# A change to a kernel

A Trainium2 kernel in Tile. Each change is traced through the code before it is run; then its result is given, and at the end why.

## The inputs

From the reference program:

~~~python
D_MODEL = 1024
BATCH = 1
SEQ = 512
DEPTH = 1
EPS = 1e-6
POOL_WINDOWS = (2, 4, 8, 16)
POOL_GROUPS = 4
POOL_WIDTH = D_MODEL // 2
POOL_GROUP_DIM = POOL_WIDTH // POOL_GROUPS
DN_HEADS = 8
DN_HEAD_DIM = 128
DN_WIDTH = DN_HEADS * DN_HEAD_DIM
CONV_WIDTH = 4
CHUNK = 64
PEER_HEADS = 8
N_KEYS = 128
N_EXPERTS = N_KEYS * N_KEYS
PEER_TOPK = 16
PEER_HALF = 128
PEER_QUERY_DIM = 2 * PEER_HALF
PEER_BLOCK = 64
SPLIT_POINTS = (
    POOL_WIDTH,
    POOL_WIDTH + 3 * DN_WIDTH,
    POOL_WIDTH + 4 * DN_WIDTH,
    POOL_WIDTH + 4 * DN_WIDTH + DN_HEADS,
    POOL_WIDTH + 4 * DN_WIDTH + 2 * DN_HEADS,
    POOL_WIDTH + 4 * DN_WIDTH + 2 * DN_HEADS + D_MODEL,
)
IN_COLS = POOL_WIDTH + 4 * DN_WIDTH + 2 * DN_HEADS + 2 * D_MODEL
SSD_HEADS = 16
SSD_HEAD_DIM = 64
SSD_INNER = SSD_HEADS * SSD_HEAD_DIM
SSD_GROUPS = 2
SSD_STATE = 128
SSD_CONV = 4
SSD_SCAN_CHUNK = CHUNK
CONV_DIM = SSD_INNER + 2 * SSD_GROUPS * SSD_STATE
SB_HEADS = 16
SB_HEAD_DIM = 64
SB_BLOCK = 128
def setup_inputs(seed=0):
    out = dict(first_inputs(seed))
    for name, value in second_inputs(seed + 1).items():
        if name != "x":
            out[name + "_2"] = value
    return out
def setup_inputs(seed=0):
    import zlib
    import numpy as np
    out = dict(_drawn_inputs(seed))
    spreads = {}
    factors = {'b_gate_2': 8.0, 'conv_b_2': 3.309}
    for name, (base, spread) in spreads.items():
        noise = np.random.default_rng([zlib.crc32(name.encode()), seed]).standard_normal(out[name].shape)
        drawn = base * np.exp(spread * noise) if base else spread * noise
        out[name] = __import__('jax').numpy.asarray(drawn.astype(out[name].dtype))
    for name, factor in factors.items():
        out[name] = (out[name] * factor).astype(out[name].dtype)
    return out
~~~

## The kernel

This version passes the check below. Parts that the changes do not touch are left out, as marked.

~~~python
from collections import deque
from contextlib import ExitStack
import numpy as np
import concourse.bass as bass
import concourse.tile as tile
from concourse import mybir
F32 = mybir.dt.float32
F32R = mybir.dt.float32r
F16 = mybir.dt.float16
BF = mybir.dt.bfloat16
I32 = mybir.dt.int32
U32 = mybir.dt.uint32
AF = mybir.ActivationFunctionType
OP = mybir.AluOpType
AX = mybir.AxisListType
PSUM = bass.MemoryType.PSUM
DRAM = bass.MemoryType.DRAM
EPS = 1e-6
DEBUG = 0
GS = 2.0 ** 15
S, D = 512, 1024
NT = 4
H1 = 8
TOPK = 16
WINS = (2, 4, 8, 16)
PAIRS = [(a, min(16, 16 // (a + 1))) for a in range(16)]
NCAND = sum(n for _, n in PAIRS)
V_MIX, V_PS, V_CW, V_DNN, V_FFN, V_NPRE = 0, 8, 12, 108, 109, 117
V_CW2, V_CB2, V_BG2, V_SSDN, V_N = 125, 173, 185, 201, 209
R_AL, R_DTB, R_AL2, R_DTB2, R_DSK, R_INV, R_IOTA, R_N = 0, 8, 16, 32, 48, 64, 128, 256
# ... lines 31 to 55 stand in the diff
            return f(*args, **kw)
        return call
class Core:
    def __init__(self, k, nc):
        self.nc = nc
        self.vector, self.scalar = Engine(k, 0, nc.vector, 0.00106), Engine(k, 1, nc.scalar, 0.0009)
    def __getattr__(self, name):
        return getattr(self.nc, name)
class K:
    def __init__(self, tc, ctx, a, plan=None):
        self.tc, self.ctx, self.a = tc, ctx, a
        self.done, self.ready, self.forced = [0.0, 0.0], {}, False
        self.nc = Core(self, tc.nc)
        self.n = 0
# ... lines 70 to 76 stand in the diff
    def nm(self, s):
        self.n += 1
        return f"{s}_{self.n}"
    def dump(self, name, ap):
        if name in self.a:
            self.nc.sync.dma_start(out=self.a[name], in_=ap)
    def spawn(self, gen, delay=0.0, slack=1.5):
        task = [gen, self.t + delay, slack]
        self.bg.append(task)
        return task
    def when(self, t):
        while self.t < t and not self.forced:
            yield t - self.t
    def dve(self, lat=0.2):
        return self.when(self.done[0] + lat)
    def act(self, lat=0.2):
        return self.when(self.done[1] + lat)
    def step(self, task):
        try:
            d = next(task[0])
        except StopIteration:
            self.bg.remove(task)
            return False
        task[1] = max(task[1], self.t - task[2]) + d
        return True
    def pump(self):
# ... lines 103 to 105 left out
        for task in list(self.bg):
            while task[1] <= self.t and self.step(task):
                pass
        self.nest = False
    def drain(self, task):
        nested, self.nest = self.nest, True
        forced, self.forced = self.forced, self.forced or nested
        while task in self.bg:
            if task[1] > self.t and not nested:
                self.t = task[1]
                for o in list(self.bg):
                    if o is not task:
                        while o[1] <= self.t and self.step(o):
                            pass
            if task in self.bg:
                self.step(task)
        self.nest, self.forced = nested, forced
    def until(self, cond):
        while not cond():
            self.t = max(self.t, min(o[1] for o in self.bg))
            self.pump()
    def mm(self, ps, l, r, **kw):
# ... lines 128 to 130 left out
        self.nc.tensor.matmul(ps, l, r, **kw)
# ... lines 132 to 137 left out
    def rsqrt(self, pool, out, v, tag):
        nc = self.nc
        shp = list(v.shape)
        t = pool.tile(shp, F32, name=self.nm("rt"), tag=tag, bufs=2)
# ... lines 142 to 166 left out
    def part(self, i):
# ... lines 168 to 174 left out
        eng = self.nc.vector if self.l_dve(i) else self.nc.gpsimd
        eng.tensor_tensor(l, raw, h.bitcast(F32), OP.subtract)
        self.parts[i] = (h, l)
        self.fetched[i] = None
        if self.more or any(raw is r for r in self.raw2):
            self.raws.append(raw)
# ... lines 181 to 185 left out
    def slab(self, name, *idx):
        i = self.cur
        self.cur += 1
        self.rec.append((name, idx))
# ... lines 190 to 201 left out
        h, l = self.parts.pop(i)
# ... lines 203 to 207 left out
    def mm3(self, ps, terms, mid=None):
# ... lines 209 to 218 left out
    def proj_feat(self, name, idxs, act, consume, bufs=2, mid=None):
# ... lines 220 to 223 left out
        if self.pending:
            feat, self.pending = self.pending, None
# ... lines 226 to 243 left out
        for i in idxs:
            h, l = self.slab(name, i)
            kc, w = h.shape[1], h.shape[2]
            for jj in range(w // 128):
                ps = self.pmm.tile([128, 512], F32, name=self.nm("pf"), tag="mm", bufs=bufs)
                sl = slice(jj * 128, jj * 128 + 128)
# ... lines 250 to 254 left out
    def proj_tok(self, name, i, act, consume, tag=("mm", 2)):
# ... lines 256 to 258 left out
        for hf in range(2):
            h, l = self.slab(name, i, hf)
            for t in range(NT):
                sl = slice(t * 128, t * 128 + 128)
# ... lines 263 to 274 left out
    def norm_feat(self, src, rs, wcol, dh, dl, tag="tp"):
# ... lines 276 to 278 left out
        self.pending = self.feat(src, dh, dl, lambda c: self.vec[:, wcol + c:wcol + c + 1])
# ... lines 280 to 286 left out
    def sumsq_rs(self, src, rs, div, junk):
        nc = self.nc
        ss = self.sm.tile([128, NT], F32, name=self.nm("ss"), tag="ss4", bufs=2)
        for t in range(NT):
            nc.scalar.activation(junk, src[:, t, :], AF.Square, accum_out=ss[:, t:t + 1])
# ... lines 292 to 295 left out
        self.nc.scalar.activation(dst, ps, AF.Tanh, scale=0.5)
# ... lines 297 to 305 left out
    def softplus(self, pool, out, x, tag):
        nc = self.nc
        shp = list(x.shape)
        def T():
            return pool.tile(shp, F32, name=self.nm("sp"), tag=tag + str(T.k), bufs=1)
# ... lines 311 to 366 left out
    def block1_(self):
        nc, a, tc = self.nc, self.a, self.tc
        vec = self.vec
        with ExitStack() as ctx:
# ... lines 371 to 373 left out
            self.dr = ctx.enter_context(tc.tile_pool(name="b1dr", bufs=1, space=DRAM))
# ... lines 375 to 393 left out
            def ba():
                pba = self.pmm.tile([128, NT, 16], F32, name="pba", tag="sc", bufs=4)
                self.ba = self.spawn(self.decay_rates(pba, self.narrow(xn, whl, pba, 4)), 1.0)
            G0 = self.delta_tiles(0)
            zs = big_tile("zs", F32, "E")
            def bg(gi, G):
                return self.spawn(self.delta_bg(gi, G, zs))
            bg0 = self.delta_qk(0, G0, xn, ba, bg)
# ... lines 402 to 410 left out
            def gate_b(i):
# ... lines 412 to 420 left out
                sgs.append(sg)
            self.pool_in(xn)
            self.pool_up(xn, merged, range(0, 4))
            self.drain(bg0)
            G1 = self.delta_tiles(1)
            bg1 = self.delta_qk(1, G1, xn, lambda: None, bg)
# ... lines 427 to 434 left out
            self.drain(bg1)
# ... lines 436 to 454 left out
            def put_h(i):
                def f(t, ps):
# ... lines 457 to 459 left out
                    for k in range(2):
                        nc.scalar.activation(junk, o[:, k, :], AF.Square, accum_out=ss[:, t + k, i:i + 1])
# ... lines 462 to 476 left out
        ps = self.pmm.tile([128, 512], F32, name=self.nm("pn"), tag="sc", bufs=bufs)
# ... lines 478 to 485 left out
    def decay_rates(self, pba, narrow):
# ... lines 487 to 502 left out
        gw = self.wk.tile([128, 512], F32, name="gw", tag="cy", bufs=5)
        gw = gw[:, :NT * (32 + H1)].rearrange("p (n h) -> p n h", n=NT)
        self.widen(gw, g, H1)
        yield from self.dve(0.3)
        gr = sm.tile([128, 512], F32R, name="gr")
        self.decay_rows(gr, gw, H1, 4)
        pg = self.pmm.tile([128, 2, NT * H1], F32, name="pg", tag="sc", bufs=4)
        self.mm(pg[:, 0, :], self.triu, g, start=True, stop=True)
        self.mm(pg[:, 1, :], self.ones, g, start=True, stop=True)
        ng = sm.tile(sh, F32, name="ng")
        nc.scalar.activation(ng, pg[:, 0, :], AF.Copy, scale=-1.0)
        eg = sm.tile(sh, F32, name="eg")
        nc.scalar.activation(eg, pg[:, 0, :], AF.Exp)
        egl = sm.tile(sh, F32, name="egl")
        nc.scalar.activation(egl, pg[:, 1, :], AF.Exp)
        gd = sm.tile(sh, F32, name="gd")
        nc.vector.tensor_tensor(gd, pg[:, 1, :], ng, OP.add)
        edl = sm.tile(sh, F32, name="edl")
        nc.scalar.activation(edl, gd, AF.Exp)
        neg = sm.tile(sh, F32, name="neg")
        nc.vector.tensor_scalar(neg, eg, -1.0, None, op0=OP.mult)
        self.dn.update(beta=beta, gr=gr, ng=ng, eg=eg, neg=neg, egl=egl, edl=edl)
# ... lines 525 to 530 stand in the diff
        for j in (2, 1, 0):
            d = 3 - j
            nc.vector.scalar_tensor_tensor(out=y[:, d:], in0=ps[:, :512 - d], scalar=cw(j), in1=y[:, d:],
                                           op0=OP.mult, op1=OP.add)
        if len(out.shape) > 2:
            y = y.rearrange("p (n t) -> p n t", n=NT)
        def silu():
            yield from self.dve(0.1)
            nc.scalar.activation(out, y, AF.Tanh, scale=0.5)
            yield from self.act(0.1)
            nc.vector.scalar_tensor_tensor(out=out, in0=out, scalar=1.0, in1=y, op0=OP.add, op1=OP.mult)
            yield from self.dve(0.2)
        return silu()
    def pool_in(self, xn):
        nc, a, vec = self.nc, self.a, self.vec
        wk = self.wk
        pw = wk.tile([128, 4, 128], F32, name="pw", tag="pw")
        nc.sync.dma_start(out=pw, in_=a["pool_w_t"])
        yhl = self.big.tile([128, 2, 4, 512], F32R, name="yhl", tag="D")
        yh, yl = self.yhl = yhl[:, 0], yhl[:, 1]
        def pool(gi, xa):
            win = WINS[gi]
# ... lines 553 to 556 left out
            while d < win:
# ... lines 558 to 571 left out
            py = self.pmm.tile([128, 512], F32, name=self.nm("py"), tag="tp", bufs=2)
            self.mm(py, pw[:, gi, :], p, start=True, stop=True)
            self.split(py, yh[:, gi, :], yl[:, gi, :], vec[:, V_PS + gi:V_PS + gi + 1])
        def put_x(gi, ps):
# ... lines 576 to 578 left out
            self.pool_last = self.spawn(pool(gi, xa), 0.5)
        self.proj_feat("w_in_t", range(0, 4), xn, put_x)
    def pool_up(self, xn, merged, blocks):
        nc, wk = self.nc, self.wk
        yh, yl = self.yhl
        for i in blocks:
# ... lines 585 to 591 left out
            if self.pool_last in self.bg:
                self.drain(self.pool_last)
            wpl = self.slab("w_pool_t", i // 2)
            for k, sgk in ((i - 1, sg0), (i, sg)):
                ps = self.pmm.tile([128, 512], F32, name=self.nm("pf"), tag="mm", bufs=2)
                sl = slice((k % 2) * 128, (k % 2) * 128 + 128)
# ... lines 598 to 602 left out
    def delta_tiles(self, gi):
        big, sm = self.big, self.sm
        HG = 4
# ... lines 606 to 612 left out
    def delta_qk(self, gi, g, xn, first, bg):
        nc, wk, sm, dn = self.nc, self.wk, self.sm, self.dn
        h0, HG = 4 * gi, 4
# ... lines 616 to 618 left out
        def late(hh, j, silu):
            yield from silu
            pk = self.pmm.tile([128, NT, 128], F32, name=self.nm("pk"), tag="tp", bufs=2)
            for n in range(NT):
                self.tr(pk[:, n, :], qk[:, hh, n, j, :], self.ident)
            jk = wk.tile([128, 128], F32, name=self.nm("sq"), tag="sq", bufs=1)
            for n in range(NT):
                nc.scalar.activation(jk, pk[:, n, :], AF.Square, accum_out=ss[:, j, n, hh:hh + 1])
            if j == 0:
                nc.vector.tensor_copy(kt[:, :, hh, :], pk)
        tasks = []
        def norms():
            while len(tasks) < 2 * HG or not self.forced and any(task in self.bg for task in tasks):
                yield 0.4
            for task in tasks:
                if task in self.bg:
                    self.drain(task)
            yield from self.act(0.3)
            sse = sm.tile([128, 2, NT, HG], F32, name=self.nm("sse"), tag="sse", bufs=2)
            nc.vector.tensor_scalar(sse, ss, 4 * EPS, None, op0=OP.add)
            rr = sm.tile([128, 2, NT, HG], F32, name=self.nm("rr"), tag="rr", bufs=2)
            self.rsqrt(sm, rr, sse, "rtqk")
            nc.vector.tensor_copy(dn["rq"][:, :, h0:h0 + HG], rr[:, 1])
            nk = sm.tile(sh, F32, name=self.nm("nk"), tag="nk", bufs=2)
            nc.vector.scalar_tensor_tensor(out=nk, in0=rr[:, 0], scalar=0.5, in1=sse[:, 0], op0=OP.mult, op1=OP.mult)
            cc = sm.tile(sh, F32, name=self.nm("cc"), tag="cc", bufs=2)
            nc.vector.tensor_tensor(cc, rr[:, 0], rr[:, 0], OP.mult)
            nc.vector.tensor_tensor(cc, cc, dn["beta"][:, :, h0:h0 + HG], OP.mult)
            g["nk"], g["cc"] = nk, cc
        g["norms"], g["v"] = norms, 0
        for hh in range(HG):
# ... lines 650 to 655 stand in the diff
            if hh == 1:
                task = bg(gi, g)
        return task
    def delta_v(self, gi, g, xn):
        nc, wk = self.nc, self.wk
        h0 = 4 * gi
        vs = g["vs"]
        def late(hh, vt, silu):
            yield from silu
            while "nk" not in g and not self.forced:
                yield 0.4
            pv = self.pmm.tile([128, NT, 128], F32, name=self.nm("pv"), tag="tp", bufs=2)
            for n in range(NT):
                self.tr(pv[:, n, :], vt[:, n * 128:(n + 1) * 128], self.ident)
            nc.vector.tensor_tensor(vs[:, :, hh, :], pv, g["nk"][:, :, hh:hh + 1].to_broadcast([128, NT, 128]),
                                    OP.mult)
# ... lines 672 to 678 stand in the diff
        h0, HG = 4 * gi, 4
        NU = HG * NT
        sh = [128, NT, HG]
        so = sm.tile(sh, F32, name=self.nm("so"), tag="so", bufs=2)
        qk, kt, vs, LT, AT = (g[k] for k in ("qk", "kt", "vs", "LT", "AT"))
        DTs = []
        while self.ba in self.bg:
            yield 0.4
        for hh in range(HG):
            h = h0 + hh
            pd = self.pmm.tile([128, NT, 128], F32, name=self.nm("pd"), tag="sc", bufs=4)
            DT = wk.tile([128, NT, 128], F32, name=self.nm("DT"), tag="DT", bufs=4)
            self.decay(pd, dn["gr"], H1, h, dn["ng"], DT)
            DTs.append(DT)
            yield 3.0
        yield from g["norms"]()
        cc = g["cc"]
        yield from self.act()
        for hh in range(HG):
            DT = DTs[hh]
            for n2 in range(2):
                pp = self.pmm.tile([128, 2, 2, 128], F32, name=self.nm("pp"), tag="sc", bufs=4)
                for i in range(2):
                    n = 2 * n2 + i
                    self.mm(pp[:, i], qk[:, hh, n, 0, :], qk[:, hh, n], start=True, stop=True)
                for i in range(2):
                    n = 2 * n2 + i
                    nc.vector.scalar_tensor_tensor(out=LT[:, hh, n, :], in0=pp[:, i, 0, :], scalar=cc[:, n, hh:hh + 1],
# ... lines 707 to 713 stand in the diff
        d2 = self.dr.tile([4 * NU, 32, 32], F32, name=self.nm("d2"), tag="d2", bufs=1)
# ... lines 715 to 731 stand in the diff
            nc.vector.tensor_tensor(V[:, :nj, m + 1:], V[:, :nj, m + 1:], tmp, OP.subtract)
# ... lines 733 to 739 stand in the diff
            bs = slice(32 * b, 32 * b + 32)
            nc.sync.dma_start(out=Uu[bs, :, bs], in_=d2[b * NU:(b + 1) * NU].rearrange("u j i -> j u i"))
        yield from self.when(self.t + 4.5)
        for b in range(4):
            bs = slice(32 * b, 32 * b + 32)
            nc.vector.transpose(Tc[bs].rearrange("p u i -> p (u i)"), Uu[bs, :, bs])
        yield from self.dve(0.5)
        Zc = wk.tile([128, NU, 32], F32, name=self.nm("Zc"), tag="DT", bufs=4)
        pz = self.pmm.tile([128, NU, 32], F32, name=self.nm("pz"), tag="sc", bufs=4)
        pz2 = self.pmm.tile([128, NU, 32], F32, name=self.nm("pz"), tag="sc", bufs=4)
        for u in range(NU):
# ... lines 751 to 757 stand in the diff
        pz = self.pmm.tile([128, NU, 32], F32, name=self.nm("pz"), tag="sc", bufs=4)
        pz2 = self.pmm.tile([128, NU, 32], F32, name=self.nm("pz"), tag="sc", bufs=4)
        for u in range(NU):
# ... lines 761 to 767 stand in the diff
        T64 = wk.tile([64, NU, 64], F32, name=self.nm("T64"), tag="W")
        Z64 = wk.tile([128, NU, 64], F32, name=self.nm("Z64"), tag="V")
        for u8 in range(2):
            us = slice(8 * u8, 8 * u8 + 8)
            pt = self.pmm.tile([64, 8, 64], F32, name=self.nm("pt64"), tag="sc", bufs=4)
# ... lines 773 to 779 stand in the diff
            pz = self.pmm.tile([128, 8, 64], F32, name=self.nm("pz64"), tag="sc", bufs=4)
# ... lines 781 to 789 stand in the diff
            pz = self.pmm.tile([64, 8, 64], F32, name=self.nm("pw64"), tag="sc", bufs=4)
            for u in range(8):
# ... lines 792 to 800 stand in the diff
        yield from self.act()
        St = wk.tile([128, HG, 128], F32, name=self.nm("St"), tag="St", bufs=1)
        for n in range(NT):
            bank = lambda s, n=n: self.pmm.tile([128, HG, 128], F32, name=self.nm(s), tag="sc", bufs=4)
            b4 = lambda t, n=n: t[:, n, h0:h0 + HG, None].to_broadcast([128, HG, 128])
            R = vs[:, n]
            if n:
                pk = bank("pks")
                for hh in range(HG):
                    self.mm(pk[:, hh, :], qk[:, hh, n, 0, :], St[:, hh, :], start=True, stop=True)
                pq = bank("pqs")
                for hh in range(HG):
                    self.mm(pq[:, hh, :], qk[:, hh, n, 1, :], St[:, hh, :], start=True, stop=True)
                R = wk.tile([128, 512], F32, name=self.nm("R"), tag="R", bufs=1).rearrange("p (h d) -> p h d", h=HG)
                for hh in range(HG):
                    nc.vector.scalar_tensor_tensor(out=R[:, hh, :], in0=pk[:, hh, :],
                                                   scalar=dn["neg"][:, n, h0 + hh:h0 + hh + 1], in1=vs[:, n, hh, :],
                                                   op0=OP.mult, op1=OP.add)
                made = self.done[0] + 0.2
                nc.vector.tensor_tensor(vs[:, n], pq, b4(dn["eg"]), OP.mult)
                yield from self.when(made)
# ... lines 822 to 826 left out
            if n < NT - 1:
# ... lines 828 to 833 left out
                if n:
                    for hh in range(HG):
                        nc.vector.scalar_tensor_tensor(out=St[:, hh, :], in0=St[:, hh, :],
                                                       scalar=dn["egl"][:, n, h0 + hh:h0 + hh + 1], in1=pS[:, hh, :],
                                                       op0=OP.mult, op1=OP.add)
                else:
                    nc.vector.tensor_copy(St, pS)
                made = self.done[0] + 0.2
            else:
                yield from self.dve()
            po = bank("po")
            for hh in range(HG):
                self.mm(po[:, hh, :], AT[:, hh, n, :], w[:, hh, :], start=True, stop=True)
            od = vs[:, n]
            if n:
                nc.vector.tensor_tensor(od, od, po, OP.add)
            else:
                nc.vector.tensor_copy(od, po)
            jk = wk.tile([128, HG, 128], F32, name=self.nm("jk"), tag="cy", bufs=5)
            nc.vector.tensor_tensor(jk, od, od, OP.mult)
            nc.vector.tensor_reduce(out=so[:, n, :], in_=jk, axis=AX.X, op=OP.add)
            yield from self.when(made)
        rq = dn["rq"][:, :, h0:h0 + HG]
        s2 = sm.tile(sh, F32, name=self.nm("s2o"), tag="s2o", bufs=2)
        nc.vector.scalar_tensor_tensor(out=s2, in0=rq, scalar=1.0 / 128, in1=rq, op0=OP.mult, op1=OP.mult)
        nc.vector.tensor_tensor(so, so, s2, OP.mult)
        nc.vector.tensor_scalar(so, so, 1.0 / 128, EPS, op0=OP.mult, op1=OP.add)
# ... lines 861 to 873 stand in the diff
            nc.vector.scalar_tensor_tensor(out=zs[:, h0 + hh, :], in0=ps, scalar=self.vec[:, V_DNN:V_DNN + 1],
                                           in1=zs[:, h0 + hh, :], op0=OP.mult, op1=OP.mult)
        yield 0.1
    def peer(self):
        with self.tc.tile_pool(name="peersm", bufs=1) as self.sm:
            self.peer_()
    def peer_(self):
        nc, a, tc, sm, big = self.nc, self.a, self.tc, self.sm, self.big
        h = self.h
        NE = 128
        ND = S - 128
        with ExitStack() as ctx:
            wk = self.wk = ctx.enter_context(tc.tile_pool(name="pwk", bufs=1))
            dr = ctx.enter_context(tc.tile_pool(name="pdr", bufs=1, space=DRAM))
            Gd = dr.tile([ND // 32, 128, 128, 32], F32, name="Gd")
            Ad = dr.tile([NE // 4, 128, 4, ND], F32, name="Ad")
            pmain = ctx.enter_context(tc.tile_pool(name="pps", bufs=1, space=PSUM))
            self.pmm = pmain
            ctx2 = ExitStack()
            self.ptp = ctx2.enter_context(tc.tile_pool(name="pps1", bufs=1, space=PSUM))
            hn = self.hn
            wf = big.tile([128, D], F32, name="wf", tag="A")
# ... lines 896 to 903 left out
            self.pending = self.feat(hn, hnh, hnl, lambda c: self.vec[:, V_FFN + c:V_FFN + c + 1], self.ptp)
# ... lines 905 to 914 left out
            qs, made, gather = [], [], []
# ... lines 916 to 922 left out
            def selects():
                ready = deque()
                for hh in range(H1):
                    while len(made) < 2 * hh + 2:
                        yield 0.5
                    if not ready:
                        yield from self.when(made[2 * hh + 1])
                        ready.append(scores(hh))
                        yield 1.5
                    sc = ready.popleft()
                    for t in range(NT):
# ... lines 934 to 937 left out
                        if t == 0:
                            yield from self.route(0, hh)
                            if hh == 0:
                                gather.append(self.spawn(self.gather(hn), slack=30.0))
                        if t == 2 and len(made) >= 2 * hh + 4 and made[2 * hh + 3] <= self.t:
                            ready.append(scores(hh + 1))
            def put_q(j, ps):
# ... lines 945 to 951 left out
                made.append(self.done[1] + 0.2)
            sel = self.spawn(selects())
            self.proj_feat("w_q_t", range(16), (hnh, hnl), put_q)
            def chain():
                while sel in self.bg:
# ... lines 957 to 960 left out
            routing = self.spawn(chain())
# ... lines 962 to 978 left out
            while routing in self.bg and n0 <= NE - 4:
                stage()
            self.drain(routing)
            if DEBUG: print("n0", n0, self.t, self.done, self.ngather)
# ... lines 983 to 1002 left out
            def up(i, whl, then=None):
                uh, ul = self.slab("up_t", i)
                wh, wl = whl
                for t in range(3):
                    sl = slice(t * 128, t * 128 + 128)
# ... lines 1008 to 1049 left out
            for _ in range(3):
                pend.append(staged())
                up(*pend.pop(0))
            for i in range(n0, NE):
# ... lines 1054 to 1056 left out
                at = wk.tile([128, ND], F32, name=self.nm("at"), tag="eq", bufs=2)
                nc.scalar.activation(at, ps, AF.Gelu)
                pend.append((i, weigh(at, gf[i // 4][:, :, i % 4, :])))
                up(*pend.pop(0))
                while si < n0 and si * (NE - n0) < (i - n0 + 1) * n0:
                    pend.append(staged())
                    up(*pend.pop(0))
            while si < n0:
                pend.append(staged())
                if si < n0:
                    up(*pend.pop(0))
            *pend, last = pend
            for p in pend:
                up(*p)
            self.drain(gather[0])
# ... lines 1072 to 1078 left out
            up(*last, add)
# ... lines 1080 to 1092 left out
    def route(self, t, head=None):
        nc, wk = self.nc, self.wk
        W = lambda n, shp, dt=F32, b=1: wk.tile(shp, dt, name=self.nm(n), tag=n, bufs=b)
        hs = slice(0, H1) if head is None else slice(head, head + 1)
        heads, nh = range(hs.start, hs.stop), hs.stop - hs.start
        v, ix = self.rv[:, t, :, hs], self.rix[:, t, :, hs]
        src = W("rsrc", [128, 2, 2, 128]).rearrange("p r f (h k) -> p r f h k", h=H1)[:, :, :, hs]
# ... lines 1100 to 1102 left out
        dst = W("cand", [128, 2, H1, NCAND])[:, :, hs]
# ... lines 1104 to 1116 left out
        tv = W("tv", [128, H1, 16])[:, hs]
        pos = W("pos", [128, H1, 16], U32)[:, hs]
        ct = W("ct", [128, 2, NCAND])
# ... lines 1120 to 1122 left out
        if t or not head:
            self.eidg = [W(f"eid{t == 0}", [128, 128], U32), W(f"gate{t == 0}", [128, H1, 16])]
# ... lines 1125 to 1127 left out
        ready = self.done[0] + 0.3
        pf = W("pf", [128, H1, 16])[:, hs]
        nc.vector.tensor_copy(pf, pos)
        ef = W("ef", [128, H1, 16])[:, hs]
        for i in range(nh):
            for k in range(16):
                eq = W("eq", [128, NCAND], b=2)
                nc.vector.scalar_tensor_tensor(out=eq, in0=self.iota[:, 0:NCAND], scalar=pf[:, i, k:k + 1],
                                               in1=cidx[:, i, :], op0=OP.is_equal, op1=OP.mult,
                                               accum_out=ef[:, i, k:k + 1])
                if i == 0 and k == 11:
                    yield from self.when(ready)
                    nc.scalar.activation(gate, gate, AF.Exp)
            yield from self.dve(-1.0)
        gs = W("gs", [128, H1])[:, hs]
# ... lines 1143 to 1149 left out
    def gates(self, t, Gd):
        nc, wk = self.nc, self.wk
        eid, gate = self.eidg
        W = lambda n, shp, dt=F32, b=1: wk.tile(shp, dt, name=self.nm(n), tag=n, bufs=b)
        i12 = W("rsrc", [128, 2, 2, 128])[:, 0]
        iu = W("pos", [128, 128], U32)
# ... lines 1156 to 1160 left out
        ps = self.ptp.tile([128, 4, 128], F32, name=self.nm("pt3"), tag="tp", bufs=2)
# ... lines 1162 to 1164 left out
        T = W("T16", [128, 4, 128], F16)
# ... lines 1166 to 1179 left out
        shp = [128, 128, 8]
        for b in range(4):
            stg = self.big.tile([128, 128, 32], F32, name=self.nm("stg"), tag="DH"[b % 2])
            for s in range(4):
                x, begin = 32 * b + 8 * s, self.t
                col = lambda k: T[:, k, None, x:x + 8].to_broadcast(shp)
                oi = W("eq", [128, 512], F32, 2).bitcast(F16).rearrange("p (i t) -> p i t", t=8)
                o0 = W("oh0", [128, 512], F32, 2).bitcast(F16).rearrange("p (i t) -> p i t", t=8)
                o1 = W("o12", [128, 2, 512], F32, 2).bitcast(F16).rearrange("p k (i t) -> p k i t", t=8)
# ... lines 1189 to 1194 left out
                yield from self.when(begin + self.gpace)
    def gather(self, hn):
        nc, a, wk = self.nc, self.a, self.wk
# ... lines 1198 to 1204 left out
        for hh in range(H1 + 1):
            for k in range(16):
                if hh < H1:
                    items.append((0, 16 * hh + k))
                if hh:
                    items.append((1, 16 * (hh - 1) + k))
        done, nf, self.ngather = [0, 0], 0, 0
        def fetch():
            nonlocal nf
            while (nf < len(items) and items[nf][1] < done[items[nf][0]] + 4
# ... lines 1215 to 1222 left out
        for n, (kind, s) in enumerate(items):
            while nf <= n:
                yield 0.5
                fetch()
            if kind == 0:
                nc.vector.scalar_tensor_tensor(out=hn[:, 3, :], in0=ru[:, s % 4, :], scalar=1.0, in1=hn[:, 0, :],
                                               op0=OP.mult, op1=OP.mult, accum_out=act[:, s:s + 1])
                if s % 16 == 15:
                    sl = slice(s - 15, s + 1)
# ... lines 1232 to 1237 left out
            done[kind] = s + 1
# ... lines 1239 to 1247 left out
        ps = self.pmm.tile([128, 512], F32, name=self.nm("pgr"), tag="sc", bufs=bufs)
# ... lines 1249 to 1263 left out
    def block2_(self):
        nc, a, tc, sm, big = self.nc, self.a, self.tc, self.sm, self.big
        vec = self.vec
        B8 = lambda n, tag, dt=F32: big.tile([128, 8, 512], dt, name=n, tag=tag)
        TK = lambda n, tag, dt=F32: big.tile([128, NT, D], dt, name=n, tag=tag)
        with ExitStack() as ctx:
            wk = self.wk = ctx.enter_context(tc.tile_pool(name="swk", bufs=1))
            self.pmm = ctx.enter_context(tc.tile_pool(name="sps", bufs=1, space=PSUM))
            ws = wk.tile([128, 8, 16], F32, name="ws2", tag="ws")
            nc.sync.dma_start(out=ws, in_=a["w_dt2"])
            xn = self.norms2(B8("x2h", "F", F32R), B8("x2l", "G", F32R), TK("x2s", "D"))
            self.wdt = wk.tile([128, 8, 32], F32R, name="ws2hl", tag="wshl")
            self.bc = wk.tile([128, 4, 512], F32, name="bc", tag="bc")
            self.bt = wk.tile([128, 2, NT, 128], F32, name="bt", tag="bt")
            xt, zt, yt, vt, og = TK("xt", "D"), TK("zt", "A"), TK("yt", "B"), TK("v2t", "H"), B8("og", "C")
            late = None
            def turn(src, dst, copy, silu):
                yield from silu
                pt = self.pmm.tile([128, NT, 128], F32, name=self.nm("ptb"), tag="tp", bufs=2)
                for n in range(NT):
                    self.tr(pt[:, n, :], src[:, n * 128:(n + 1) * 128], self.ident)
                copy(dst, pt)
            def put_bc(j, ps):
                if j == 1:
                    self.split(ws, self.wdt[:, :, 0:16], self.wdt[:, :, 16:32])
# ... lines 1289 to 1295 stand in the diff
                nonlocal late
# ... lines 1297 to 1302 stand in the diff
                self.proj_tok("w_z2_t", i, xn,
                              lambda t, ps, i=i: self.silu2(zt[:, t:t + 2, i * 256:i * 256 + 256], ps))
            for i in range(4):
                self.proj_tok("w_v2_t", i, xn,
                              lambda t, ps, i=i: nc.scalar.copy(vt[:, t:t + 2, i * 256:i * 256 + 256], ps))
            yf = {}
            norm = self.spawn(self.scan_norm(scan, yt, zt, yf, B8))
            self.proj_feat("w_in2_t", range(28, 36), xn, lambda j, ps: self.silu2(og[:, j, :], ps))
            sgs = [self.gate2(xn, 36 + i, i) for i in range(4)]
            self.drain(norm)
            merged = B8("merged2", "B")
            for i in range(8):
                if i >= 4:
                    sgs.append(self.gate2(xn, 36 + i, i))
                self.proj_feat("w_ssd_t", [i], yf["hl"], lambda j, ps, i=i:
                               nc.vector.scalar_tensor_tensor(out=merged[:, i, :], in0=sgs[i], scalar=1.0, in1=ps,
                                                              op0=OP.add, op1=OP.mult))
            self.dump("d_m1", merged)
        with ExitStack() as ctx:
            wk = self.wk = ctx.enter_context(tc.tile_pool(name="bwk", bufs=1))
            self.pmm = ctx.enter_context(tc.tile_pool(name="bps", bufs=1, space=PSUM))
            oh, ol = B8("oh2", "D", F32R), B8("ol2", "A", F32R)
# ... lines 1325 to 1332 left out
            lanes = [self.stick(s_, vt, og, oh, ol) for s_ in range(2)]
            go = lambda s_: next(lanes[s_], None)
            def qk_slab(f, which, mid):
                def put(j, ps):
# ... lines 1337 to 1339 left out
                    half = (slice(0, 64), slice(64, 128))
# ... lines 1341 to 1358 left out
            def filler(f, which, mid):
                if f < 8:
                    qk_slab(f, which, mid)
                else:
                    i = len(sgs)
                    sgs.append(self.gate2(xn, 44 + i, 8 + i, mid, AF.Identity))
# ... lines 1365 to 1392 left out
            while len(sgs) < NG:
                sgs.append(self.gate2(xn, 44 + len(sgs), 8 + len(sgs)))
            for i in range(8):
                if i >= NG:
                    sgs.append(self.gate2(xn, 44 + i, 8 + i))
# ... lines 1398 to 1403 left out
        with ExitStack() as ctx:
# ... lines 1405 to 1412 left out
            def put_o(i):
                def f(t, ps):
                    sl = slice(i * 256, i * 256 + 256)
                    for k in range(2):
                        nc.scalar.activation(junk, ps[:, k, :], AF.Square, accum_out=ss[:, t + k, i:i + 1])
# ... lines 1418 to 1433 left out
    def norm_tile(self, t):
        nc, h, hw = self.nc, self.h, self.hw
        nc.vector.tensor_tensor(hw[:, t, :], h[:, t, :], self.wf, OP.mult)
        for k, v in enumerate((h, hw)):
            nc.scalar.activation(self.junk2, v[:, t, :], AF.Square, accum_out=self.ss2[:, k, t:t + 1])
    def norms2(self, xnh, xnl, xs):
# ... lines 1440 to 1452 left out
        self.pending = self.feat(xs, xnh, xnl, lambda c: self.vec[:, V_NPRE + c:V_NPRE + c + 1])
# ... lines 1454 to 1459 left out
        self.spawn(finish())
        self.x2 = h
        return xnh, xnl
    def scan_rates(self, xn):
        nc, a, sm, wk = self.nc, self.a, self.sm, self.wk
# ... lines 1465 to 1497 left out
        self.spawn(rates())
    def scan(self, xt, yt, late):
        while late in self.bg:
            yield 1.0
        nc, wk, r, bc, bt = self.nc, self.wk, self.sr, self.bc, self.bt
        St = wk.tile([128, 2, 8, 64], F32, name="St2", tag="St2")
        cbs = wk.tile([128, 2, NT, 128], F32, name="cbs", tag="cbs")
        for g in range(2):
            pc = self.pmm.tile([128, NT, 128], F32, name=self.nm("pcb"), tag="sc", bufs=2)
            for n in range(NT):
                ns = slice(n * 128, n * 128 + 128)
# ... lines 1509 to 1544 left out
        def within(h):
            DT = DTs.pop(h)
# ... lines 1547 to 1573 left out
    def scan_norm(self, task, yt, zt, yf, B8):
        nc, sm = self.nc, self.sm
        while task in self.bg:
            yield 1.0
        s8 = sm.tile([128, NT, 2], F32, name="s8g")
        for t in range(NT):
            nc.vector.tensor_tensor(yt[:, t, :], yt[:, t, :], zt[:, t, :], OP.mult)
            for g in range(2):
                nc.scalar.activation(zt[:, t, g * 512:(g + 1) * 512], yt[:, t, g * 512:(g + 1) * 512], AF.Square,
                                     accum_out=s8[:, t, g:g + 1])
# ... lines 1584 to 1602 left out
    def stick(self, s_, vt, og, oh, ol):
        nc, wk = self.nc, self.wk
        ds = slice(64 * s_, 64 * s_ + 64)
        seg = [(0, 512), (512, 384), (1024, 256), (896, 128)]
        parts = [slice(0, 512), slice(512, 1280)]
        W = lambda n, dt=F32: wk.tile([128, 1280], dt, name=self.nm(n), tag=n, bufs=1)
        for f in range(8):
# ... lines 1610 to 1616 left out
            for kb in range(NT):
                c, n = seg[kb]
                ks = slice(kb * 128, kb * 128 + 128)
                self.mm(ps[:, c:c + n], k[:, ks], q[:, kb * 128:512], start=False, stop=False, skip_group_check=True)
                self.mm(ps[:, c:c + n], kl[ds, ks], q[ds, kb * 128:512], start=False, stop=False, skip_group_check=True)
            e = W("sbe")
# ... lines 1623 to 1627 left out
            hi, lo = W("sbh", F32R), W("sbl", F32R)
# ... lines 1629 to 1642 left out
            e = W("sbw")
# ... lines 1644 to 1647 left out
            for kb in range(NT):
                c, n = seg[kb]
                self.mm(ps[ds, kb * 128:512], vt[:, kb, h * 64:h * 64 + 64], e[:, c:c + n],
# ... lines 1651 to 1732 left out
def tensors(nc, arrays, outs):
# ... lines 1734 to 1736 left out
    for name, shape in outs.items():
        a[name] = nc.dram_tensor(name, shape, F32, kind="ExternalOutput").ap()
    return a
def program(arrays, outs, run, wrap=None):
    nc = new_core()
    plan = emit(nc, tensors(nc, arrays, outs), run)
    nc = new_core()
    emit(nc, tensors(nc, arrays, outs), run, plan, wrap)
# ... lines 1745 to 1751 left out
~~~

## The check

Each version is built for the chip and then run in the instruction-level simulator with its race detector on. The run must end, and the outputs must be finite and agree with the reference within bounds. A version can fail by a data race, a semaphore race, a deadlock, NaN or inf, wrong values, a read of memory that it has not written, or a refusal by the build. The simulator fills memory that was never written with NaN and refuses most reads of bytes that still belong to an earlier tile. Tile gives a tile its slot at its first write; tiles of one tag take their slots in the order in which the code first writes them, while other ready work may be reordered; a deadlock over slots is found when the kernel is built.

## Change 1, to the kernel above

~~~diff
--- before.py
+++ after.py
@@ -31,25 +31,28 @@
 B_FFN, B_FIN, B_POST = 0, 1024, 2048
 class Engine:
     def __init__(self, k, i, eng, per_elem):
-        self.k, self.i, self.eng, self.per_elem = k, i, eng, per_elem
+        self.k, self.i, self.eng, self.per_elem, self.last = k, i, eng, per_elem, []
     def __getattr__(self, name):
         f = getattr(self.eng, name)
         if name == "dma_start" or not callable(f):
             return f
         def call(*args, **kw):
-            k, n, start, outs = self.k, 0, 0.0, []
+            k, n, start, outs, chained = self.k, 0, 0.0, [], 0.0
             named = [(i == 0 and "out" not in kw, v) for i, v in enumerate(args)]
             named += [(key in ("out", "accum_out"), v) for key, v in kw.items()]
             for out, ap in named:
                 if not hasattr(ap, "dtype"):
                     continue
                 n = max(n, int(np.prod(ap.shape[1:])) / (2 if ap.dtype == F16 else 1))
+                if ap.name in self.last and not out:
+                    chained = 0.125
                 by, end = k.ready.get(ap.name, (None, 0.0))
                 if by != self.i:
                     start = max(start, end)
                 if out:
                     outs.append(ap.name)
-            cost = 0.07 + 0.065 * ("accum_out" in kw) + 0.06 * (n < 64) + n * self.per_elem
+            cost = 0.07 + 0.065 * ("accum_out" in kw) + chained + n * self.per_elem
+            self.last = outs
             k.done[self.i] = end = max(k.done[self.i], k.t, start) + cost
             for name in outs:
                 k.ready[name] = self.i, end + 0.1
@@ -70,7 +73,7 @@
         self.plan, self.rec = plan, []
         self.fetched, self.parts, self.cur = {}, {}, 0
         self.t, self.bg, self.nest = 0.0, [], False
-        self.pending = None
+        self.pending, self.convs = None, []
         self.pace, self.pace2, self.gpace = 4.5, 1.0, 4.0
         self.rpace, self.space, self.routed = 3.4, 2.2, 0
         self.l_dve = lambda i: False
@@ -525,6 +528,9 @@
         self.dump("d_beta", beta); self.dump("d_g", g)
     def conv(self, f, ps, base, nf, out, bias=None):
         nc, vec = self.nc, self.vec
+        self.convs = [task for task in self.convs if task in self.bg]
+        while len(self.convs) > 1:
+            self.drain(self.convs.pop(0))
         cw = lambda j: vec[:, base + j * nf + f:base + j * nf + f + 1]
         y = self.wk.tile([128, 512], F32, name=self.nm("cy"), tag="cy", bufs=5)
         nc.scalar.activation(y, ps, AF.Identity, scale=cw(3), **({} if bias is None else dict(bias=bias)))
@@ -650,6 +656,7 @@
             def put(j, ps, hh=hh):
                 silu = self.conv((8 if j == 0 else 0) + h0 + hh, ps, V_CW, 24, qk[:, hh, :, j, :])
                 tasks.append(self.spawn(late(hh, j, silu)))
+                self.convs.append(tasks[-1])
             self.proj_feat("w_in_t", [4 + 2 * (h0 + hh), 5 + 2 * (h0 + hh)], xn, put)
             if hh == 0:
                 first()
@@ -672,7 +679,7 @@
             g["v"] += 1
         def putv(hh, ps):
             vt = wk.tile([128, 512], F32, name=self.nm("vt"), tag="cy", bufs=5)
-            self.spawn(late(hh, vt, self.conv(16 + h0 + hh, ps, V_CW, 24, vt)))
+            self.convs.append(self.spawn(late(hh, vt, self.conv(16 + h0 + hh, ps, V_CW, 24, vt))))
         self.proj_feat("w_in_t", range(20 + h0, 24 + h0), xn, putv)
     def delta_bg(self, gi, g, zs):
         nc, wk, sm, dn = self.nc, self.wk, self.sm, self.dn
@@ -707,7 +714,7 @@
                                                    in1=DT[:, n, :], op0=OP.mult, op1=OP.mult)
                 nc.vector.tensor_tensor(AT[:, hh, 2 * n2:2 * n2 + 2, :], pp[:, :, 1, :], DT[:, 2 * n2:2 * n2 + 2, :],
                                         OP.mult)
-                yield 2.0
+                yield 1.6
         LTu = LT.rearrange("p h n i -> p (h n) i")
         U, Uu = LT, LTu
         d1 = self.dr.tile([4 * NU, 32, 32], F32, name=self.nm("d1"), tag="d1", bufs=1)
@@ -715,17 +722,20 @@
         for b in range(4):
             bs = slice(32 * b, 32 * b + 32)
             nc.sync.dma_start(out=d1[b * NU:(b + 1) * NU].rearrange("u j i -> j u i"), in_=LTu[bs, :, bs])
-        W = wk.tile([4 * NU, 32, 32], F32, name=self.nm("W"), tag="W")
-        yield 4.0
-        nc.sync.dma_start(out=W, in_=d1)
-        V = wk.tile([4 * NU, 32, 32], F32, name=self.nm("V"), tag="V")
-        tm = wk.tile([4 * NU, 256], F32, name=self.nm("Vt"), tag="Vt")
+        W = wk.tile([128, 32, 32], F32, name=self.nm("W"), tag="W")
+        V = wk.tile([128, 16, 32], F32, name=self.nm("V"), tag="V")
+        tm = wk.tile([128, 256], F32, name=self.nm("Vt"), tag="Vt")
         nc.vector.memset(V, 0.0)
-        nc.vector.memset(V.rearrange("p j i -> p (j i)")[:, ::33], 1.0)
-        yield 3.0
+        par = (slice(0, 64), slice(64, 128))
+        for k in range(2):
+            nc.vector.memset(V[par[k]].rearrange("p j i -> p (j i)")[:, k::34], 1.0)
+        yield 3.5
+        nc.sync.dma_start(out=W[par[0]], in_=d1)
+        nc.scalar.dma_start(out=W[par[1]], in_=d1)
+        yield 3.5
         for m in range(31):
-            nj, ni = m + 1, 31 - m
-            shp = [4 * NU, nj, ni]
+            nj, ni = m // 2 + 1, 31 - m
+            shp = [128, nj, ni]
             tmp = tm[:, :nj * ni].rearrange("p (j i) -> p j i", j=nj)
             nc.vector.tensor_tensor(tmp, V[:, :nj, m:m + 1].to_broadcast(shp),
                                     W[:, m:m + 1, m + 1:].to_broadcast(shp), OP.mult)
@@ -733,7 +743,9 @@
             if m % 2:
                 yield from self.dve(-1.0)
         yield from self.dve(-0.5)
-        nc.sync.dma_start(out=d2, in_=V)
+        d2p = d2.rearrange("u (j k) i -> k u j i", k=2)
+        nc.sync.dma_start(out=d2p[0], in_=V[par[0]])
+        nc.scalar.dma_start(out=d2p[1], in_=V[par[1]])
         yield from self.when(self.done[0] + 4.0)
         Tc = wk.tile([128, NU, 32], F32, name=self.nm("Tc"), tag="DT", bufs=4)
         for b in range(4):
@@ -751,7 +763,7 @@
             self.mm(pz[0:64, u, :], LTu[0:32, u, 0:64], Tc[0:32, u, :], start=True, stop=True)
             self.mm(pz2[64:128, u, :], LTu[64:96, u, 64:128], Tc[64:96, u, :], start=True, stop=True)
             if u % 4 == 3 and u < NU - 1:
-                yield 1.3
+                yield 0.9
         nc.scalar.copy(Zc[32:64], pz[32:64])
         nc.scalar.copy(Zc[96:128], pz2[96:128])
         yield from self.act()
@@ -761,7 +773,7 @@
             self.mm(pz[0:32, u, :], Zc[32:64, u, :], Uu[32:64, u, 32:64], start=True, stop=True)
             self.mm(pz2[64:96, u, :], Zc[96:128, u, :], Uu[96:128, u, 96:128], start=True, stop=True)
             if u % 4 == 3 and u < NU - 1:
-                yield 1.3
+                yield 0.9
         nc.scalar.activation(Uu[0:32, :, 32:64], pz[0:32], AF.Copy, scale=-1.0)
         nc.scalar.activation(Uu[64:96, :, 96:128], pz2[64:96], AF.Copy, scale=-1.0)
         yield from self.act()
@@ -773,7 +785,7 @@
             for u in range(8):
                 self.tr(pt[:, u, :], Uu[0:64, 8 * u8 + u, 0:64], self.ident[0:64, 0:64])
             nc.vector.tensor_copy(T64[:, us, :], pt)
-            yield 1.3
+            yield 0.9
         yield from self.dve()
         for u8 in range(2):
             us = slice(8 * u8, 8 * u8 + 8)
@@ -781,9 +793,9 @@
             for u in range(8):
                 self.mm(pz[:, u, :], LTu[0:64, 8 * u8 + u, :], T64[:, 8 * u8 + u, :], start=True, stop=True)
                 if u == 3:
-                    yield 1.3
+                    yield 0.9
             nc.scalar.copy(Z64[64:128, us, :], pz[64:128])
-            yield 1.3
+            yield 0.9
         yield from self.act()
         for u8 in range(2):
             us = slice(8 * u8, 8 * u8 + 8)
@@ -792,9 +804,9 @@
                 self.mm(pz[:, u, :], Z64[64:128, 8 * u8 + u, :], Uu[64:128, 8 * u8 + u, 64:128],
                                  start=True, stop=True)
                 if u == 3:
-                    yield 1.3
+                    yield 0.9
             nc.scalar.activation(Uu[0:64, us, 64:128], pz, AF.Copy, scale=-1.0)
-            yield 1.3
+            yield 0.9
         while g["v"] < HG:
             yield 1.0
         yield from self.dve()
@@ -861,13 +873,15 @@
         ro = sm.tile(sh, F32, name=self.nm("ro"), tag="ro", bufs=2)
         self.rsqrt(sm, ro, so, "rto")
         nc.vector.scalar_tensor_tensor(out=ro, in0=rq, scalar=0.5 * 128.0 ** -0.5, in1=ro, op0=OP.mult, op1=OP.mult)
+        made = []
         for hh in range(HG):
             nc.vector.tensor_tensor(vs[:, :, hh, :], vs[:, :, hh, :],
                                     ro[:, :, hh:hh + 1].to_broadcast([128, NT, 128]), OP.mult)
+            made.append(self.done[0] + 0.3)
         while self.zdone < h0 + HG:
-            yield 2.0
-        yield 5.0
+            yield 1.0
         for hh in range(HG):
+            yield from self.when(made[hh])
             ps = self.pmm.tile([128, 512], F32, name=self.nm("tpo"), tag="sc", bufs=4)
             for t in range(NT):
                 self.tr(ps[:, t * 128:(t + 1) * 128], vs[:, t, hh, :], self.ident)
@@ -1289,7 +1303,7 @@
                 silu = self.conv(8 + j, ps, V_CW2, 12, self.bc[:, j, :], bias=vec[:, V_CB2 + 8 + j:V_CB2 + 9 + j])
                 if j < 2:
                     silu = turn(self.bc[:, j, :], self.bt[:, j], nc.scalar.copy, silu)
-                self.spawn(silu)
+                self.convs.append(self.spawn(silu))
             self.proj_feat("w_in2_t", range(8, 12), xn, put_bc)
             self.scan_rates(xn)
             def put_xs(f, ps):
@@ -1297,6 +1311,7 @@
                 y = wk.tile([128, 512], F32, name=self.nm("xsf"), tag="cy", bufs=5)
                 silu = self.conv(f, ps, V_CW2, 12, y, bias=vec[:, V_CB2 + f:V_CB2 + f + 1])
                 late = self.spawn(turn(y, xt[:, :, f * 128:(f + 1) * 128], nc.vector.tensor_copy, silu))
+                self.convs.append(late)
             self.proj_feat("w_in2_t", range(0, 8), xn, put_xs)
             scan = self.spawn(self.scan(xt, yt, late))
             for i in range(4):
~~~

### Trace

1. The hunks in order.
- `Engine`: the cost estimate gains `chained` and loses the `n < 64` term. It touches `k.done` and `k.ready`, hence emission order.
- `K.__init__`: new list `self.convs`.
- `conv`: drains older conv tasks before allocating `y` (tag "cy", bufs=5).
- `put`, `putv`: the `late` tasks join `self.convs`.
- `delta_bg`: `yield 2.0` becomes 1.6.
- Inversion: `W` [128,32,32], `V` [128,16,32], `tm` [128,256], new memsets, two loads of `d1`, `nj = m // 2 + 1`.
- Store of `V` as two DMAs into views of `d2`.
- Several `yield 1.3` become 0.9 (PSUM tag "sc").
- Tail of `delta_bg`: waits by `made[hh]`.
- `put_bc`, `put_xs`: tasks join `self.convs`.

2. Shapes. HG=4 and NT=4 give NU=16, so `d1` and `d2` are [64,32,32]. The old `V` was [64,32,32], with partition u, row j and column i, starting as the identity (stride 33). The new `V` puts rows j=2j'+k on partition half k. Does the memset give the identity? The flat index of (j', 2j'+k) is 32j'+2j'+k = 34j'+k. For k=0, `0::34` over 512 gives 0 to 510, 16 elements. For k=1 it gives 1 to 511, 16 elements. The last is row j'=15, column 31, which is j=31. It matches, and `memset(V, 0.0)` covers all bytes first.

3. The loop. The update is `V[j, i>m] -= V[j,m] * W[m,i]`, and each row depends only on itself and `W`, so rows may be split across partitions.
- m=0: nj=1, ni=31. The even half holds row 0 (needed). The odd half holds row 1, with V[1,0]=0.
- m=1: nj=1, rows 0 and 1, both needed.
- m=15: nj=8, rows 0 to 15, 8×16=128 elements of `tm`.
- m=30: nj=16, ni=1. Rows 0 to 30 are needed, and row 31 has V[31,30]=0.

An extra row j=m+1 has zero at column m, since an update at step m' ≤ m is scaled by V[j,m'], which is zero for m' < j. It subtracts 0×W, which is 0 for finite `W`. `nj*ni` peaks near 136 (m=14: 8×17), under 256. The arithmetic is unchanged.

4. Operands. `W[par[0]]` and `W[par[1]]` are each [64,32,32], like `d1`, so both halves are written before the first read. `V`, `W` and `tmp` all start at partition 0, so the two SBUF inputs share a quadrant. The memset on partitions 64 to 127 has no input. The ACT queue issues a plain fp32 DMA, which the Trainium skill, "DMA: Bandwidth & Descriptors", lists as HWDGE like SP. That page warns that DMAs are ordered only by completion semaphores. Here both loads read `d1` after its four tracked stores, and they write disjoint partitions.

5. The store. `d2p[k][u, j', i]` is `d2[u, 2j'+k, i]`, shape [64,16,32], equal to `V[par[k]]`. The two DMAs write alternate 128-byte rows, with no byte twice, and together cover `d2`. The partition stays dim 0 on the SBUF side. The readers `d2[b * NU:(b + 1) * NU]` are emitted afterwards and overlap both writes, so both are tracked predecessors.

6. Space and tag sharing. `W` was 4 KiB per partition and remains so. Tag "V" is sized by its largest tile: `Z64` is 16×64×4 = 4096 bytes, so the slot stays 4 KiB with `V` at 2 KiB. `tm` stays 1 KiB. Could the earlier memset of `V` block a slot? For group 1 the previous holder is `Z64` of group 0, whose readers are emitted before `self.drain(bg0)` returns, ahead of `delta_qk(1, ...)`. `T64` takes tag "W" after the loop's last read of `W`. No cycle arises.

7. The drain in `conv`, q/k path. At the third `conv`, up to two tasks are alive, and the oldest is drained. Whether the drain is nested depends on `self.nest`; the first lines of `pump` are left out. Either way `late` runs `silu` to the end, then transposes, squares and copies in program order. `when` only paces emission. Can a non-nested drain step `delta_bg` into `norms` too early? `norms` loops while `len(tasks) < 2 * HG` or any task is in `self.bg`. The `not self.forced` escape needs `forced`, which only a nested drain sets, and a nested drain steps only its own task. `ss` is thus complete at `sse`.

8. The drain, v path. `late` waits `while "nk" not in g and not self.forced`, then reads `g["nk"]`. A forced drain before `norms` would fail in Python. `putv` is the consume callback of `proj_feat`, called from the main line as `put` is, so `nested` is false there. The drain then advances `self.t` and steps the other tasks, `delta_bg` among them. That task needs `self.ba` finished and eight q/k tasks finished, all spawned earlier in `delta_qk`. So "nk" arrives and the loop ends. The call site of `delta_v` is left out.

9. Tag "cy" pressure. Each `putv` uses `vt` and `y`. `y` is first written in `conv`, and `vt` only at the Tanh inside `silu`. With the drain, at most one older task is unfinished when a new `y` is written: its `y` and `vt`, then the new `y` and `vt`, four slots. One further tile (`gw` or `jk`) makes five. `jk` is written and reduced with no yield between, and `gw` spans one yield in `decay_rates`. The readers of any recycled slot are therefore emitted before the new first write. `put_xs` counts the same. The drain tightens this bound, so reorderings from the new cost estimate have room.

10. Block 2 ordering. `scan` starts once `late`, the last `put_xs` task, has left `self.bg`. Is the one before it finished? At f=7 tasks up to f=5 are drained or done. Tasks f=6 and f=7 have identical step sequences, and `pump` visits `self.bg` in spawn order. Their `when` targets are read from `done`, which only grows. Task 6 reaches each step first, so `xt` is written in full. The `put_bc` tasks are drained by the following convs, which places `bc` and `bt` before `scan`.

11. Shorter yields. Tag "sc" has four slots. `pz` and `pz2` take two across a yield, as before, and `pt` or `pz64` take one. The count held does not change, only what interleaves. `self.ba` also uses "sc" but ends before `delta_bg` proceeds. Any other users of "sc" in the same window would be in lines left out.

12. Tail. The `yield 5.0` is removed. It carried no semaphore. The transposes read `vs[:, t, hh, :]`, scaled by instructions emitted above. The final multiply reads `zs[:, h0 + hh, :]`, guarded by `while self.zdone < h0 + HG`, which remains. The line that raises `zdone` is left out. Under a forced drain `when` returns at once.

13. Weighing. No printed line yields a fault. The riskiest new data access is the split store of `V` into `d2p`, closed by `"u (j k) i -> k u j i"` agreeing with the memset stride `k::34`. The riskiest control change is the drain in `putv`, closed by the non-nested drain stepping `delta_bg`. What remains is a slot cycle from the changed emission order, bounded for "cy" in step 9 and unchanged in count for "sc". The forecast is a pass.

Verdict before the run: it passes the check (chance of passing: 77 in 100).

### Result

The version passed the check.

## Why change 1 passed

A near version deadlocked:

~~~text
DeadlockException: Deadlock detected!
Tile xsf_2464_17308 (needed by I-17383, InstActivation from kernel.py::59) is waiting for a slot of tag 'cy' of pool 'swk' (bufs=5); all of that tag's slots are held by cy_2460_17273, cy_2465_17309, cy_2470_17346, xsf_2451_17204, xsf_2459_17272.
If the tiles on a line above must be live at the same time, raise bufs= for their tag or give some of them another tag.
  line 1759, in kernel: nc = program(arrays, {"out": (S, D)}, K.main)
  line 1752, in program: plan = emit(nc, tensors(nc, arrays, outs), run)
  line 1733, in emit: with tile.TileContext(nc) as tc:
~~~

From that version to this one:

~~~diff
--- before.py
+++ after.py
@@ -74,5 +74,5 @@
         self.fetched, self.parts, self.cur = {}, {}, 0
         self.t, self.bg, self.nest = 0.0, [], False
-        self.pending = None
+        self.pending, self.convs = None, []
         self.pace, self.pace2, self.gpace = 4.5, 1.0, 4.0
         self.rpace, self.space, self.routed = 3.4, 2.2, 0
@@ -529,4 +529,7 @@
     def conv(self, f, ps, base, nf, out, bias=None):
         nc, vec = self.nc, self.vec
+        self.convs = [task for task in self.convs if task in self.bg]
+        while len(self.convs) > 1:
+            self.drain(self.convs.pop(0))
         cw = lambda j: vec[:, base + j * nf + f:base + j * nf + f + 1]
         y = self.wk.tile([128, 512], F32, name=self.nm("cy"), tag="cy", bufs=5)
@@ -654,4 +657,5 @@
                 silu = self.conv((8 if j == 0 else 0) + h0 + hh, ps, V_CW, 24, qk[:, hh, :, j, :])
                 tasks.append(self.spawn(late(hh, j, silu)))
+                self.convs.append(tasks[-1])
             self.proj_feat("w_in_t", [4 + 2 * (h0 + hh), 5 + 2 * (h0 + hh)], xn, put)
             if hh == 0:
@@ -676,5 +680,5 @@
         def putv(hh, ps):
             vt = wk.tile([128, 512], F32, name=self.nm("vt"), tag="cy", bufs=5)
-            self.spawn(late(hh, vt, self.conv(16 + h0 + hh, ps, V_CW, 24, vt)))
+            self.convs.append(self.spawn(late(hh, vt, self.conv(16 + h0 + hh, ps, V_CW, 24, vt))))
         self.proj_feat("w_in_t", range(20 + h0, 24 + h0), xn, putv)
     def delta_bg(self, gi, g, zs):
@@ -1300,5 +1304,5 @@
                 if j < 2:
                     silu = turn(self.bc[:, j, :], self.bt[:, j], nc.scalar.copy, silu)
-                self.spawn(silu)
+                self.convs.append(self.spawn(silu))
             self.proj_feat("w_in2_t", range(8, 12), xn, put_bc)
             self.scan_rates(xn)
@@ -1308,4 +1312,5 @@
                 silu = self.conv(f, ps, V_CW2, 12, y, bias=vec[:, V_CB2 + f:V_CB2 + f + 1])
                 late = self.spawn(turn(y, xt[:, :, f * 128:(f + 1) * 128], nc.vector.tensor_copy, silu))
+                self.convs.append(late)
             self.proj_feat("w_in2_t", range(0, 8), xn, put_xs)
             scan = self.spawn(self.scan(xt, yt, late))
~~~

The tight place is tag "cy" with bufs=5 in `put_xs`. Each call needs two tiles of it: conv's `y`, written at once, and the "xsf" tile, first written only at the Tanh inside the spawned task. The rule comes from the check's description and the message, not from a skill page: a tile gets its slot at its first write and holds it until its readers finish.

The near version had no bound on unfinished conv tasks. Its message shows five holders: cy_2460, cy_2465, cy_2470, xsf_2451 and xsf_2459. With the waiting xsf_2464 that makes six tiles from four calls. cy_2470, of a later call, took a slot before xsf_2464. The message does not name the edge that closes the cycle; likely the holders' readers were ordered behind that Tanh.

`while len(self.convs) > 1: self.drain(self.convs.pop(0))`, fed by `self.convs.append(late)`, leaves at most one older task unfinished when a new `y` is written. Two tasks hold at most four slots. The calls that own xsf_2451, xsf_2459 and cy_2460 would be fully emitted before cy_2470 is written.

The kernel before the change passed without this drain. Likely the pacing from its older cost estimate finished the tasks sooner (not run in isolation). The simulator pass settles nothing about the chip.

The trace in hindsight. Step 9 decided it: one older task plus the new one, four slots of five, and "`put_xs` counts the same". 

Step 9 treated the drain as extra room, and step 13 ranked the slot cycle last. The near version's deadlock shows that the drain is more than extra room: with this pacing and bufs=5, the version without it deadlocks.

Step 8 took `nested` as false in `putv` from left-out lines of `proj_feat`. Step 9's list of further "cy" tiles (`gw`, `jk`) covers printed lines only. Steps 7, 11 and 12 also rested on left-out lines: `self.nest`, any other "sc" users and `zdone`. The pass settles these doubts for this emission order, along with the split inversion of steps 2 to 5.

To carry over. When a change alters the estimate that paces the emission of spawned tasks, count how many tiles of a shared tag can be live at each first write and compare that with bufs. Look for a line that bounds the unfinished tasks whatever the timing.
